# A change to a kernel

A Trainium2 kernel in raw Bass. Each change is traced through the code before it is run; then its result is given, and at the end why.

## The inputs

From the reference program:

~~~python
D_MODEL = 1024
BATCH = 1
SEQ = 256
DEPTH = 2
GRID_W = 64
CTX_LEN = 256
HEAD_DIM = 64
Q_BLOCK = 128
ROPE_THETA = 10000.0
NORM_EPS = 1e-6
GQA_HEADS = 8
GQA_KV_HEADS = 2
NA_HEADS = 4
NA_WIN_R = 8
NA_WIN_C = 16
RWKV_HEADS = 4
RWKV_N = 64
RWKV_W = RWKV_HEADS * RWKV_N
RWKV_DECAY_LORA = 32
RWKV_AAA_LORA = 32
RWKV_GATE_LORA = 64
RWKV_GN_EPS = 64e-5
MLA_HEADS = 4
MLA_Q_LORA = 384
MLA_KV_LORA = 256
MLA_NOPE = 64
MLA_ROPE = 32
MLA_V = 64
N_BRANCH = 4
GQA_W = GQA_HEADS * HEAD_DIM
NA_W = NA_HEADS * HEAD_DIM
MLA_W = MLA_HEADS * MLA_V
BRANCH_WIDTHS = (GQA_W, NA_W, RWKV_W, MLA_W)
MIX_W = GQA_W + NA_W + RWKV_W + MLA_W
IN_SPLITS = (GQA_W, GQA_KV_HEADS * HEAD_DIM, GQA_KV_HEADS * HEAD_DIM, NA_W, NA_W, NA_W,
             RWKV_W, RWKV_W, RWKV_W, MLA_Q_LORA, MLA_KV_LORA, MLA_ROPE, N_BRANCH * D_MODEL)
ALL_PARTS = (0, 1, 2, 3, 4, 5, 6, 7, 8, 9, 10, 11, 12)
KV_PARTS = (1, 2, 4, 5, 7, 8, 10, 11)
DENSE_FF = 2816
N_EXPERTS = 8
TOP_K = 2
EXPERT_FF = 1408
~~~

The reference program's inputs, by name, type and shape:

~~~text
x: float32 [1, 256, 1024]
c: float32 [1, 1024]
ctx: float32 [1, 256, 1024]
c_ctx: float32 [1024]
w_mod: float32 [2, 1024, 6144]
b_mod: float32 [2, 6144]
norm_mix_pre: float32 [2, 1024]
norm_mix_post: float32 [2, 1024]
norm_ffn_pre: float32 [2, 1024]
norm_ffn_post: float32 [2, 1024]
w_in: float32 [2, 1024, 7072]
gqa_q_norm: float32 [2, 64]
gqa_k_norm: float32 [2, 64]
na_rpb: float32 [2, 4, 15, 31]
rwkv_mu_x: float32 [2, 3, 1024]
rwkv_mu_p: float32 [2, 3, 256]
rwkv_w0: float32 [2, 2, 256]
rwkv_w1: float32 [2, 2, 1024, 32]
rwkv_w2: float32 [2, 2, 32, 256]
rwkv_a0: float32 [2, 2, 256]
rwkv_a1: float32 [2, 2, 1024, 32]
rwkv_a2: float32 [2, 2, 32, 256]
rwkv_g1: float32 [2, 2, 1024, 64]
rwkv_g2: float32 [2, 2, 64, 256]
rwkv_k_k: float32 [2, 256]
rwkv_k_a: float32 [2, 256]
rwkv_r_k: float32 [2, 4, 64]
rwkv_ln_w: float32 [2, 256]
rwkv_ln_b: float32 [2, 256]
mla_q_norm: float32 [2, 384]
mla_w_uq: float32 [2, 384, 384]
mla_kv_norm: float32 [2, 256]
mla_w_ukv: float32 [2, 256, 512]
w_branch: float32 [2, 1280, 1024]
w_out: float32 [2, 1024, 1024]
ffn_w_gate: float32 [1, 1024, 2816]
ffn_w_up: float32 [1, 1024, 2816]
ffn_w_down: float32 [1, 2816, 1024]
moe_w_router: float32 [1, 1024, 8]
moe_b_router: float32 [1, 8]
moe_w_gate: float32 [1, 8, 1024, 1408]
moe_w_up: float32 [1, 8, 1024, 1408]
moe_w_down: float32 [1, 8, 1408, 1024]
~~~

## The kernel

This version passes the check below. Parts that the changes do not touch are left out, as marked.

~~~python
import math
from contextlib import ExitStack
import numpy as np
import concourse.bass as bass
from concourse import mybir
F32 = mybir.dt.float32
F16 = mybir.dt.float16
ALU = mybir.AluOpType
ACT = mybir.ActivationFunctionType
AX = mybir.AxisListType
P = 128
D = 1024
SEQ = 256
CTX = 256
TOK = CTX + SEQ
DEPTH = 2
GRID_W = 64
GRID_H = SEQ // GRID_W
KD = D // P
TILES = TOK // P
HEAD = 64
NORM_EPS = 1e-6
GN_EPS = 64e-5
FF = 2816
FFC = FF // P
EXPERTS = 8
EFF = 1408
EFC = EFF // P
CHUNK = 64
LEVELS = 6
DECAY = math.exp(-0.5)
NA_ROWS = 2 * 8 - 1
NA_COLS = 2 * 16 - 1
NEG = -1e30
BRANCH_CHUNKS = (4, 2, 2, 2)
BRANCH_FIRST = (0, 4, 6, 8)
Z_Q, Z_K, Z_NQ, Z_NK, Z_R, Z_RK, Z_RV, Z_LMU, Z_CQ, Z_CKV, Z_KR = 0, 4, 5, 7, 9, 11, 13, 15, 17, 20, 22
Z_CHUNKS = 23
Z_STREAM = ([(Z_Q + i, True) for i in range(4)] + [(Z_K, False)]
# ... lines 40 to 42 left out
SLAB = 8
RING = 4
PARTS = 3
WSCALE = 64.0
UNSCALE = 1.0 / WSCALE
MOD_SLABS = 6 * KD
Z_SLABS = len(Z_STREAM)
Z_EVEN, Z_ODD = (Z_SLABS + 5) // 2, (Z_SLABS + 4) // 2
V_SLABS = 3
MLA_SLABS = 3
MERGE_SLABS = (4 * KD * KD + 10 * KD) // SLAB
OUT_SLABS = KD
FFN_SLABS = 2 * FFC + FFC * KD // SLAB
MOE_SLABS = EXPERTS * (2 * EFC + EFC * KD // SLAB)
LAYER_Z = []
SLABS = 0
for _l in range(DEPTH):
    LAYER_Z.append(SLABS + MOD_SLABS + Z_SLABS + V_SLABS + MLA_SLABS)
    SLABS = LAYER_Z[-1] + MERGE_SLABS + OUT_SLABS + (FFN_SLABS, MOE_SLABS)[_l]
V_BMOD, V_NMPRE, V_NMPOST, V_NFPRE, V_NFPOST = 0, 48, 56, 64, 72
V_MUP, V_QG, V_KG, V_MQ, V_MKV = 80, 86, 87, 88, 91
V_COLS = 93
B_W0, B_A0, B_KK, B_KA, B_RK, B_LNW, B_LNB = 0, 512, 1024, 1280, 1536, 1792, 2048
B_COLS = 2304
C_ID, C_ONES, C_BLK, C_ROT, C_ROTM, C_TRI, C_LEV, C_ROPE, C_EPS, C_LOW, C_FOLD = 0, 128, 256, 384, 512, 640, 1152, 1920, 2944, 2946, 3010
C_COLS = 3012
RW_ORDER = ((0, 1, 2, 3), (1, 0, 3, 2))
CHUNK_ORDER = ((0, 1), (1, 0))
class Steps:
    def __init__(self, eng, sem):
        self.eng, self.sem, self.n = eng, sem, 0
    def did(self, ins):
        ins.then_inc(self.sem, 1)
        self.n += 1
        return ins
    def settle(self):
        if self.n:
            self.eng.wait_ge(self.sem, self.n)
def build(nc, t):
    ctx = ExitStack()
    with ctx:
        def sb(name, cols, dt=F32):
            return ctx.enter_context(nc.sbuf_tensor(name, [P, cols], dt))
        sems = {}
        def S(name):
            if name not in sems:
                sems[name] = ctx.enter_context(nc.semaphore(name))
            return sems[name]
# ... lines 91 to 97 left out
        rkv = sb("rkv", TILES * 768)[:, :].rearrange("p (t c) -> p t c", t=TILES)
        kk = sb("kk", TILES * 256)[:, :].rearrange("p (t c) -> p t c", t=TILES)
        state = sb("state", 3 * 256)[:, :].rearrange("p (s j v) -> p s j v", s=3, j=4)
        lor = sb("lor", 2 * TOK)[:, :].rearrange("p (k t) -> p k t", k=2)
        yr = sb("yr", TILES * 256)[:, :].rearrange("p (t c) -> p t c", t=TILES)
        rows = sb("rows", B_COLS)[:, :]
        lora2 = sb("lora2", 512)[:, :]
# ... lines 105 to 114 left out
        small = sb("small", 108)[:, :]
        bank = [ctx.enter_context(nc.psum_tensor(f"bank{i}", [P, 512], F32))[:, :] for i in range(8)]
        ident = cst[:, C_ID:C_ID + P]
        ones = cst[:, C_ONES:C_ONES + P]
        blk = cst[:, C_BLK:C_BLK + P]
        eps_col = cst[:, C_EPS:C_EPS + 1]
        gn_eps_col = cst[:, C_EPS + 1:C_EPS + 2]
        def tri(i):
            return cst[:, C_TRI + i * P:C_TRI + (i + 1) * P]
        def level(i):
            return cst[:, C_LEV + i * P:C_LEV + (i + 1) * P]
        def rope(i):
            return cst[:, C_ROPE + i * SEQ:C_ROPE + (i + 1) * SEQ]
        zT = arena[:, 0:Z_CHUNKS * TOK].rearrange("p (k t) -> p k t", k=Z_CHUNKS)
        MID = Z_CHUNKS * TOK
        mid = arena[:, MID:MID + KD * TOK].rearrange("p (k t) -> p k t", k=KD)
        VT = MID + KD * TOK
# ... lines 132 to 142 left out
        bias = arena[:, Z_R * TOK:Z_R * TOK + 2048].rearrange("p (j h c) -> p j h c", j=2, h=4)
# ... lines 144 to 147 left out
        at = [0]
        def cut(n):
            at[0] += n
            return arena[:, at[0] - n:at[0]]
        sw, aa, gg, kd, bb, eL, eN, eX, eA, Bd, Be = (cut(512).rearrange("p (d c) -> p d c", d=2) for _ in range(11))
        fmt_flat = cut(2048)
        fmt = fmt_flat.rearrange("p (q a t) -> p q a t", q=4, a=4)
        am = cut(4096).rearrange("p (u a t) -> p u a t", u=8, a=4)
        ct = cut(2048).rearrange("p (s u t) -> p s u t", s=2, u=8)
        Tm = cut(1024).rearrange("p (u t) -> p u t", u=8)
        TT = cut(1024).rearrange("p (u t) -> p u t", u=8)
        Xs = cut(1024).rearrange("p (u t) -> p u t", u=8)
        m1 = cut(512).rearrange("p (q t) -> p q t", q=4)
        gh = cut(1024).rearrange("p (c x q v) -> p c x q v", c=2, x=2, q=4)
        g0, h0 = gh[:, :, 0], gh[:, :, 1]
        ecol = small[:, 100:108]
        assert at[0] <= VT + TILES * 640
        rhs2, nwu = Xs, Tm
        oo = fmt_flat[:, 0:512]
        t1, t2 = eN, Bd
# ... lines 168 to 176 left out
        rt = small[:, 12:]
        def qs(l):
            return slice(0, TOK) if l < DEPTH - 1 else slice(CTX, TOK)
        def segs(l):
            return [(slice(CTX, TOK), 0)] + ([(slice(0, CTX), 1)] if l < DEPTH - 1 else [])
        def qtiles(l):
            return range(TILES) if l < DEPTH - 1 else range(CTX // P, TILES)
        def units(l):
            return [(tt, h) for tt in qtiles(l) for h in range(16)]
        def unit_q(tt, h):
            c = slice(tt * P, (tt + 1) * P)
            if h < 8:
                return zT[64 * (h // 4):64 * (h // 4) + 64, Z_Q + h % 4, c]
            if h < 12:
                return zT[64 * (h % 2):64 * (h % 2) + 64, Z_NQ + (h - 8) // 2, c]
            return mid[:, h - 12, c]
        def unit_keys(tt):
            return CTX if tt < CTX // P else TOK
        def unit_k(tt, h):
            c = slice(0, unit_keys(tt))
            if h < 8:
                return zT[64 * (h // 4):64 * (h // 4) + 64, Z_K, c]
            if h < 12:
                return zT[64 * (h % 2):64 * (h % 2) + 64, Z_NK + (h - 8) // 2, c]
            return mid[:, 4 + h - 12, c]
        def unit_v(h, j):
            col = 64 * (h // 4) if h < 8 else 128 + 64 * (h - 8) if h < 12 else 384 + 64 * (h - 12)
            return vT[:, j, col:col + 64]
        def scores(u):
            return bank[(0, 1, 5)[u % 3]]
        def attended(u):
            return bank[(4, 7, 6)[u % 3]]
        def unit_scale(h):
            return HEAD ** -0.5 if h < 12 else 96 ** -0.5
        NORMS = [([Z_Q + i], blk, HEAD, [V_QG]) for i in range(4)] + [([Z_K], blk, HEAD, [V_KG]),
                 ([Z_CQ + i for i in range(3)], ones, 384, [V_MQ + i for i in range(3)]),
                 ([Z_CKV + i for i in range(2)], ones, 256, [V_MKV + i for i in range(2)])]
        def norm_cols(l, g):
            return qs(l) if g < 4 or g == 5 else slice(0, TOK)
        def rotations(l):
            gq = [(zT[:, Z_Q + i, CTX:TOK], 0) for i in range(4)] + [(zT[:, Z_K, CTX:TOK], 0)]
            return gq + [(zT[:, Z_KR, CTX:TOK], 1)] + [(mid[:, i, CTX:TOK], 1) for i in range(4)]
        T_LAT = CTX // P
        def out_rounds_before(l, j):
            return j if l == 0 else TILES + max(0, j - CTX // P)
        def unit_out(tt, h):
            chunk = h // 2 if h < 12 else 8 + (h - 12) // 2
            return slice(64 * (h % 2), 64 * (h % 2) + 64), chunk, slice(tt * P, (tt + 1) * P)
        def fresh_slab(seen, split, blocks):
            seen[0] += blocks
            first = split[0]
            split[0] = max(first, min((seen[0] - 1) // SLAB + PARTS, SLABS))
            return range(first, split[0])
        def post_out(l, which, m):
            w = qs(l).stop - qs(l).start
            if l % 2 and which:
                return bank[4 + m // 2][:, 256 * (m % 2):256 * (m % 2) + 256]
            return bank[4 + m % 4][:, 0:w]
        def post_bank_free(pe, l, which, m):
            if m >= 4:
                pe.wait_ge(S("po_sq"), KD * (2 * l + which) + m - 3)
# ... lines 238 to 250 left out
        def post_sum(pe, l, which):
            q, pc = qs(l), 2 * l + which
            for k in range(KD):
                pe.wait_ge(S("po_sq"), KD * pc + k + 1)
                ins = pe.matmul(bank[0][:, 0:q.stop - q.start], ones, sqy[:, k, q], start=k == 0, stop=k == KD - 1)
            ins.then_inc(S("po_ss"), 1)
# ... lines 257 to 271 left out
        RQ = 2 * 2
        ROUNDS = TILES
        LAYER_VEC_LOADS = 4
# ... lines 275 to 332 left out
        def _(act):
            A = Steps(act, S("act_steps"))
            def rsqrt(out, src, scale, eps, sem):
                A.did(act.activation(out, src, ACT.Ln, bias=eps, scale=scale))
                A.settle()
                act.activation(out, out, ACT.Exp, scale=-0.5).then_inc(sem, 1)
            seen, high = [0], [0]
            def highs(blocks):
                for c in fresh_slab(seen, high, blocks):
                    act.wait_ge(S(f"slab_in{c % RING}"), 16 * (c // RING + 1))
                    if c >= PARTS:
                        act.wait_ge(S("slab_used"), c - PARTS + 1)
                    act.activation(parts[:, c % PARTS, 0], ring[:, c % RING], ACT.Copy, scale=WSCALE).then_inc(S("split_hi"), 1)
# ... lines 346 to 354 left out
            for l in range(DEPTH):
# ... lines 356 to 429 left out
                U = units(l)
# ... lines 431 to 456 left out
                for j in range(ROUNDS):
                    rr = l * ROUNDS + j
                    out = RW_ORDER[0][j] in qtiles(l)
                    act.wait_ge(S("w_pre"), 2 * rr + 1)
                    act.activation(sw, sw, ACT.Sigmoid).then_inc(S("w_sig"), 1)
                    act.wait_ge(S("w_pre"), 2 * rr + 2)
                    act.activation(aa, aa, ACT.Sigmoid).then_inc(S("w_sig"), 1)
                    act.wait_ge(S("w_mm"), 3 * rr + 3)
                    for d in range(2):
                        ins = act.activation(gg[:, d], bank[4 + d][:, 0:256], ACT.Copy)
                    ins.then_inc(S("gg"), 1)
                    act.wait_ge(S("cum"), rr + 1)
                    for dst, b, s in ((eL, 3, -DECAY), (eN, 3, DECAY), (eX, 4, -DECAY), (eA, 5, -DECAY)):
                        act.activation(dst, bank[b].rearrange("p (d c) -> p d c", d=2), ACT.Exp, scale=s
                                       ).then_inc(S("decays"), 1)
                    for c in range(2):
                        act.activation(ecol[:, 4 * c:4 * c + 4], bank[6 + c][:, 0:4], ACT.Exp, scale=-DECAY).then_inc(S("decays"), 1)
                    for i in range(0, RQ, 2):
                        act.wait_ge(S("fm_tr"), RQ * rr + i + 1)
                        act.activation(fmt[:, i], bank[i].rearrange("p (a t) -> p a t", a=4), ACT.Copy
                                       ).then_inc(S("fm_a"), 1)
# ... lines 478 to 481 left out
                    for lev in range(1, LEVELS):
                        for d in range(2):
                            act.wait_ge(S("x_mm"), 10 * rr + 2 * (lev - 1) + d + 1)
                            if lev > 1:
                                act.wait_ge(S("yt_mm"), 10 * rr + 2 * (lev - 2) + d + 1)
                            act.activation(Xs[:, 4 * d:4 * d + 4], bank[2 + d].rearrange("p (u t) -> p u t", u=4),
                                           ACT.Copy).then_inc(S("x_ev"), 1)
                    act.wait_ge(S("av_mm"), rr + 1)
                    act.activation(rhs2[:, :, 64:128], bank[0].rearrange("p (u c) -> p u c", u=8), ACT.Copy
# ... lines 491 to 496 left out
                    for c in range(2):
                        act.activation(gh[:, c], bank[(5, 1)[c]].rearrange("p (x q v) -> p x q v", x=2, q=4), ACT.Copy
                                       ).then_inc(S("g0_ev"), 1)
                    if out:
                        no = out_rounds_before(l, j)
                        act.wait_ge(S("o_var"), no + 1)
                        A.did(act.activation(rt[:, 16:24], rt[:, 16:24], ACT.Ln, scale=1.0 / HEAD, bias=gn_eps_col))
                        A.settle()
                        act.activation(rt[:, 16:24], rt[:, 16:24], ACT.Exp, scale=-0.5).then_inc(S("o_rs"), 1)
# ... lines 506 to 553 left out
        def _(pe):
            slabs = [0]
            def mm(out, lhsT, rhs, start=True, stop=True, skip=False):
                return pe.matmul(out, lhsT, rhs, start=start, stop=stop, skip_group_check=skip)
            def slab():
                n = slabs[0]
                slabs[0] += 1
                pe.wait_ge(S("split_lo"), n + 1)
                return parts[:, n % PARTS]
            def frees_last(ins):
                if slabs[0] > 1:
                    ins.then_inc(S("slab_used"), 1)
# ... lines 566 to 580 left out
            def by_token(out, x_of, w_of, n):
                for k in range(n):
                    mm(out, x_of(0, k), w_of(0, k), k == 0, False)
                    mm(out, x_of(1, k), w_of(0, k), False, False)
                    ins = mm(out, x_of(0, k), w_of(1, k), False, k == n - 1)
                return ins
# ... lines 587 to 592 left out
            for l in range(DEPTH):
# ... lines 594 to 674 left out
                ROT = 2
# ... lines 676 to 730 left out
                for j in range(ROUNDS):
# ... lines 732 to 734 left out
                    U8 = [(d, h, 4 * d + h, 2 * d + h // 2, slice(64 * (h % 2), 64 * (h % 2) + 64)) for d in range(2) for h in range(4)]
                    def v_of(d, h, rows_=slice(0, P)):
                        return rkv[rows_, tau[d], 512 + 64 * h:576 + 64 * h]
                    if out_rounds_before(l, j):
                        pe.wait_ge(S("o_read"), 2 * out_rounds_before(l, j))
                    for b in range(3):
                        for d in range(2):
                            if b < 2:
                                r0, g, c0, kr = 64 * b + 32 * d, 0, 0, 32
                            else:
                                r0, g, c0, kr = 64 * d, 1, 256, 64
                            ins = mm(bank[2 * b + d][:, 0:256], lor[r0:r0 + kr, g, tau[d] * P:(tau[d] + 1) * P],
                                     lora2[r0:r0 + kr, c0:c0 + 256])
                        ins.then_inc(S("w_mm"), 1)
                    pe.wait_ge(S("w_sig"), 2 * rr + 1)
                    pe.wait_ge(S("w_pre"), 2 * rr + 2)
                    pe.wait_ge(S("gg"), rr + 1)
                    for b, of in ((3, (1, 3)), (4, (0, 2)), (5, (2, 0))):
                        for d in range(2):
                            mm(bank[b][:, 256 * d:256 * d + 256], tri(of[d]), sw[:, d, :])
                    for d in range(2):
                        for hp in range(2):
                            for c in range(2):
                                ins = mm(bank[6 + c][:, 2 * d + hp:2 * d + hp + 1],
                                         sw[64 * c:64 * c + 64, d, P * hp:P * hp + P], ones[64 * c:64 * c + 64, 0:1])
                    ins.then_inc(S("cum"), 1)
# ... lines 761 to 766 left out
                    for d, h, u, qq, hh in U8:
# ... lines 768 to 771 left out
                        elif u == 0:
                            pe.wait_ge(S("decays"), 6 * (rr + 1))
                        b = bank[4 + u % 4]
                        mm(b[:, 0:256], fmt[hh, qq, 2], fmt[hh, qq, 0:2])
                        mm(b[:, 256:512], fmt[hh, qq, 3], fmt[hh, qq, 0:2]).then_inc(S("a_mm"), 1)
                    for d in range(2):
                        pe.wait_ge(S("tt0"), 2 * rr + d + 1)
# ... lines 779 to 799 left out
                    for d, h, u, qq, hh in U8:
# ... lines 801 to 822 left out
                    pe.wait_ge(S("g0_ev"), 2 * (rr + 1))
                    for s in range(2):
                        pe.wait_ge(S("st"), 2 * rr + s + l + 1)
                        for d, h, u, qq, hh in U8:
                            ins = mm(bank[6][hh, 256 * s + 64 * qq:256 * s + 64 * qq + 64], g0[hh, CHUNK_ORDER[d][s], qq],
                                     state[hh, (2 * j + s) % 3, qq])
                        ins.then_inc(S("st_mm"), 1)
                    if out:
                        pe.wait_ge(S("m1"), rr + 1)
                        for d, h, u, qq, hh in U8:
                            o = bank[(7, 3)[h % 2]][:, 64 * qq:64 * qq + 64]
                            mm(o, am[:, u, 3], v_of(d, h), True, False, True)
                            mm(o, am[:, u, 1], nwu[:, u, 64:128], False, False, True)
                            for s in range(2):
                                c = CHUNK_ORDER[d][s]
                                cs = slice(64 * c, 64 * c + 64)
                                ins = mm(o[cs, :], m1[hh, qq, cs], state[hh, (2 * j + s) % 3, qq], False, s == 1, True)
                        ins.then_inc(S("o_mm"), 1)
                yb = TILES * l
                for i, tt in enumerate(qtiles(l)):
# ... lines 843 to 914 left out
        def _(dve):
            V = Steps(dve, S("vec_steps"))
            vs = S("vec_steps")
            def bc(x, *shape):
                return x.broadcast_to(list(shape))
            seen, low = [0], [0]
            def lows(blocks):
                for c in fresh_slab(seen, low, blocks):
                    dve.wait_ge(S("split_hi"), c + 1)
                    dve.scalar_tensor_tensor(out=parts[:, c % PARTS, 1], in0=ring[:, c % RING], scalar=WSCALE, in1=parts[:, c % PARTS, 0],
                                             op0=ALU.mult, op1=ALU.subtract).then_inc(S("split_lo"), 1)
# ... lines 926 to 937 left out
            for l in range(DEPTH):
# ... lines 939 to 1107 left out
                V.did(dve.memset(yr, 0.0))
                dve.memset(state[:, 0], 0.0).then_inc(S("st"), 1)
                for j in range(ROUNDS):
                    rr = l * ROUNDS + j
                    tau = [RW_ORDER[d][j] for d in range(2)]
                    out = RW_ORDER[0][j] in qtiles(l)
                    for b, (dst, row) in enumerate(((sw, B_W0), (aa, B_A0))):
                        dve.wait_ge(S("w_mm"), 3 * rr + b + 1)
                        for d in range(2):
                            ins = dve.tensor_tensor(dst[:, d], bank[2 * b + d][:, 0:256], rows[:, row + 256 * d:row + 256 * d + 256], ALU.add)
                        ins.then_inc(S("w_pre"), 1)
                    dve.wait_ge(S("w_sig"), 2 * rr + 2)
                    ka = rows[:, B_KA:B_KA + 256]
                    V.did(dve.scalar_tensor_tensor(out=kd, in0=aa, scalar=-1.0, in1=bc(ka.unsqueeze(1), P, 2, 256), op0=ALU.add, op1=ALU.mult))
                    for d in range(2):
                        V.did(dve.tensor_tensor(bb[:, d], kk[:, tau[d]], aa[:, d], ALU.mult))
                    V.settle()
                    for d in range(2):
                        V.did(dve.scalar_tensor_tensor(out=kd[:, d], in0=kd[:, d], scalar=1.0, in1=rkv[:, tau[d], 256:512], op0=ALU.add, op1=ALU.mult))
                    V.settle()
                    dve.wait_ge(S("decays"), 6 * (rr + 1))
# ... lines 1129 to 1134 left out
                    dve.tensor_tensor(eA, eA, kd, ALU.mult).then_inc(S("prod_end"), 1)
# ... lines 1136 to 1152 left out
                    for lev in range(1, LEVELS):
                        for d in range(2):
# ... lines 1155 to 1162 left out
                            dve.tensor_tensor(TT[:, half], TT[:, half], bank[6 + d].rearrange("p (u t) -> p u t", u=4),
                                              ALU.subtract).then_inc(S("inv"), 1)
                    dve.wait_ge(S("m1_mm"), rr + 1)
                    dve.tensor_tensor(m1, bank[4].rearrange("p (q t) -> p q t", q=4), fmt[:, :, 1, :], ALU.add).then_inc(S("m1"), 1)
                    dve.wait_ge(S("g0_ev"), 2 * (rr + 1))
                    for s in range(2):
                        dve.wait_ge(S("st"), 2 * rr + s + l + 1)
                        new = state[:, (2 * j + s + 1) % 3]
                        for qq in range(RQ):
                            c = CHUNK_ORDER[qq // 2][s]
                            V.did(dve.scalar_tensor_tensor(out=new[:, qq], in0=state[:, (2 * j + s) % 3, qq],
                                                           scalar=ecol[:, 4 * c + qq:4 * c + qq + 1],
# ... lines 1175 to 1177 left out
                        dve.tensor_tensor(new, new, bank[6][:, 256 * s:256 * s + 256].rearrange("p (q v) -> p q v", q=4),
                                          ALU.add).then_inc(S("st"), 1)
                    if out:
                        no = out_rounds_before(l, j)
                        o3 = oo.rearrange("p (u c) -> p u c", u=8)
                        o2 = oo.rearrange("p (d c) -> p d c", d=2)
                        t13 = t1.rearrange("p d (h c) -> p (d h) c", h=4)
                        t23 = t2.rearrange("p d (h c) -> p (d h) c", h=4)
                        dve.wait_ge(S("o_mm"), no + 1)
                        dve.wait_ge(S("m1"), rr + 1)
                        o4 = oo.rearrange("p (q x c) -> p q x c", q=4, x=2)
                        for x, b in enumerate((7, 3)):
                            dve.tensor_copy(o4[:, :, x, :], bank[b][:, 0:256].rearrange("p (q c) -> p q c", q=4)).then_inc(S("o_read"), 1)
                        dve.wait_ge(S("o_read"), 2 * (no + 1))
                        V.did(dve.tensor_reduce(rt[:, 24:32], o3, AX.X, ALU.add))
                        V.settle()
                        V.did(dve.tensor_scalar(rt[:, 24:32], rt[:, 24:32], 1.0 / HEAD, None, ALU.mult))
                        V.settle()
                        V.did(dve.tensor_tensor(o3, o3, bc(rt[:, 24:32].unsqueeze(2), P, 8, 64), ALU.subtract))
                        V.settle()
                        V.did(dve.tensor_tensor(t13, o3, o3, ALU.mult))
                        V.settle()
                        dve.tensor_reduce(rt[:, 16:24], t13, AX.X, ALU.add).then_inc(S("o_var"), 1)
                        dve.wait_ge(S("o_rs"), no + 1)
                        V.did(dve.tensor_tensor(o3, o3, bc(rt[:, 16:24].unsqueeze(2), P, 8, 64), ALU.mult))
                        for d in range(2):
                            V.did(dve.tensor_tensor(t1[:, d], rkv[:, tau[d], 0:256], kd[:, d], ALU.mult))
                        V.settle()
                        V.did(dve.tensor_tensor(t1, t1, bc(rows[:, B_RK:B_RK + 256].unsqueeze(1), P, 2, 256), ALU.mult))
                        V.did(dve.tensor_tensor(o2, o2, bc(rows[:, B_LNW:B_LNW + 256].unsqueeze(1), P, 2, 256), ALU.mult))
                        V.settle()
                        V.did(dve.tensor_reduce(rt[:, 24:32], t13, AX.X, ALU.add))
                        V.did(dve.tensor_tensor(o2, o2, bc(rows[:, B_LNB:B_LNB + 256].unsqueeze(1), P, 2, 256), ALU.add))
                        V.settle()
                        for d in range(2):
                            V.did(dve.tensor_tensor(t2[:, d].rearrange("p (h c) -> p h c", h=4), rkv[:, tau[d], 512:768].rearrange("p (h c) -> p h c", h=4),
                                                    bc(rt[:, 24 + 4 * d:28 + 4 * d].unsqueeze(2), P, 4, 64), ALU.mult))
                        V.settle()
                        V.did(dve.tensor_tensor(o2, o2, t2, ALU.add))
                        V.settle()
                        V.did(dve.tensor_tensor(o2, o2, gg, ALU.mult))
                        V.settle()
                        for d in range(2):
                            ins = dve.tensor_tensor(yr[:, tau[d]], yr[:, tau[d]], o2[:, d], ALU.add)
                        ins.then_inc(S("yr"), 1)
                        dve.wait_ge(S("yr"), no + 1)
# ... lines 1224 to 1346 left out
    for lev in range(LEVELS):
# ... lines 1348 to 1376 left out
def cut_blocks(w):
    r, c = w.shape
    return w.reshape(r // P, P, c // P, P).transpose(0, 2, 1, 3)
def by_output(w):
    b = cut_blocks(w)
    return b.transpose(1, 0, 2, 3).reshape(-1, P, P)
def columns(v):
    return np.ascontiguousarray(np.asarray(v).reshape(-1, P).T)
def padded(w, c):
    out = np.zeros((w.shape[0], c), w.dtype)
    out[:, :w.shape[1]] = w
    return out
def lay_out(i):
    i = {k: np.asarray(v) for k, v in i.items()}
    blocks, vecs, muxs, rows, lora2s, lws, rpbs = [], [], [], [], [], [], []
# ... lines 1392 to 1395 left out
        part = [w[:, o[n]:o[n + 1]] for n in range(13)]
        heads = part[0].reshape(D, 8, HEAD)[:, [0, 4, 1, 5, 2, 6, 3, 7]].reshape(D, 512)
        kr = np.zeros((D, P), np.float32)
# ... lines 1399 to 1406 left out
        gates, br = cut_blocks(part[12]), cut_blocks(i["w_branch"][l])
# ... lines 1408 to 1444 left out
    wr = np.concatenate([i["moe_w_router"][0].reshape(KD, P, EXPERTS).transpose(1, 0, 2).reshape(P, KD * EXPERTS),
                         np.tile(i["moe_b_router"][0][None, :], (P, 1))], 1)
    return {"w": slabs, "vec": np.concatenate(vecs, 1), "mux": np.stack(muxs), "rows": np.stack(rows), "lora2": np.stack(lora2s), "lw": np.stack(lws),
            "rpb": rpb, "sel": sel, "cst": cst, "x": fm, "c2": c2, "wr": wr}
def program(nc, arrays):
    t = {name: nc.dram_tensor(f"in_{name}", a.shape, mybir.dt.from_np(a.dtype), kind="ExternalInput").ap() for name, a in arrays.items()}
    t["scratch"] = nc.dram_tensor("rel_bias", [DEPTH * 4 * 7, GRID_W * GRID_W], F32, kind="Internal").ap()
    t["out"] = nc.dram_tensor("out_0", [P, KD, SEQ], F32, kind="ExternalOutput").ap()
    build(nc, t)
def kernel(**inputs):
    import concourse.bacc as bacc
    from concourse.bass_utils import run_bass_kernel_spmd as run
    nc = bacc.Bacc("TRN2", target_bir_lowering=False, num_devices=1)
    arrays = {name: np.ascontiguousarray(a) for name, a in lay_out(inputs).items()}
    program(nc, arrays)
    r = run(nc, [{f"in_{name}": a for name, a in arrays.items()}], core_ids=[0])
    got = r.results[0]["out_0"]
    return np.ascontiguousarray(got.transpose(2, 1, 0).reshape(1, SEQ, D))
~~~

## The check

Each version is built for the chip and then run in the instruction-level simulator with its race detector on. The run must end, and the outputs must be finite and agree with the reference within bounds. A version can fail by a data race, a semaphore race, a deadlock, NaN or inf, wrong values, a read of memory that it has not written, or a refusal by the build. The simulator fills memory that was never written with NaN and refuses most reads of bytes that still belong to an earlier tile. The race detector takes semaphore waits and drains, with what follows from them, as order. Queue order serves between TensorE's matmuls and transposes, except in the row-tile case below; on another engine it does not order a compute instruction's write after an earlier compute instruction's read, whatever the distance. It also counts as data races, when nothing orders them, two engines on one PSUM bank and 32-partition quadrant, reads included; two matmuls from different row tiles of one tiling mode into one bank and quadrant; and two Pool instructions in which different Q7 cores both read or both write the same 16 partitions, the cores being counted from each operand's start partition. A wait on an engine's compute instruction covers its earlier compute instructions. Most reads of SBUF or PSUM bytes last written under another tensor's name are refused, padding included.

## Change 1, to the kernel above

~~~diff
--- before.py
+++ after.py
@@ -145,6 +145,7 @@
         probT = arena[:, Z_LMU * TOK:Z_LMU * TOK + 2 * TOK].rearrange("p (s c) -> p s c", s=2)
         prob = arena[:, Z_CQ * TOK:Z_CQ * TOK + 3 * TOK].rearrange("p (s c) -> p s c", s=3)
         nmax, bmax, rsum, rinv = (small[:, 3 * i:3 * i + 3] for i in range(4))
+        rt_ = small[:, 12:]
         at = [0]
         def cut(n):
             at[0] += n
@@ -163,7 +164,8 @@
         ecol = small[:, 100:108]
         assert at[0] <= VT + TILES * 640
         rhs2, nwu = Xs, Tm
-        oo = fmt_flat[:, 0:512]
+        oo = gg.rearrange("p d c -> p (d c)")
+        bonus = rt_[:, 80:88]
         t1, t2 = eN, Bd
         merged = arena[:, 0:KD * TOK].rearrange("p (k t) -> p k t", k=KD)
         m16 = arena[:, 2 * KD * TOK:3 * KD * TOK].bitcast(F16).rearrange("p (x k t) -> p x k t", x=2, k=KD)
@@ -219,6 +221,8 @@
         T_LAT = CTX // P
         def out_rounds_before(l, j):
             return j if l == 0 else TILES + max(0, j - CTX // P)
+        def has_out(l, j):
+            return RW_ORDER[0][j] in qtiles(l)
         def unit_out(tt, h):
             chunk = h // 2 if h < 12 else 8 + (h - 12) // 2
             return slice(64 * (h % 2), 64 * (h % 2) + 64), chunk, slice(tt * P, (tt + 1) * P)
@@ -336,6 +340,15 @@
                 A.did(act.activation(out, src, ACT.Ln, bias=eps, scale=scale))
                 A.settle()
                 act.activation(out, out, ACT.Exp, scale=-0.5).then_inc(sem, 1)
+            def rates(rr):
+                for n, x in enumerate((sw, aa)):
+                    act.wait_ge(S("w_pre"), 2 * rr + n + 1)
+                    act.activation(x, x, ACT.Sigmoid).then_inc(S("w_sig"), 1)
+            def deviation(no):
+                act.wait_ge(S("o_var"), no + 1)
+                A.did(act.activation(rt[:, 16:24], rt[:, 16:24], ACT.Ln, scale=1.0 / HEAD, bias=gn_eps_col))
+                A.settle()
+                act.activation(rt[:, 16:24], rt[:, 16:24], ACT.Exp, scale=-0.5).then_inc(S("o_rs"), 1)
             seen, high = [0], [0]
             def highs(blocks):
                 for c in fresh_slab(seen, high, blocks):
@@ -457,20 +470,13 @@
                 for j in range(ROUNDS):
                     rr = l * ROUNDS + j
                     out = RW_ORDER[0][j] in qtiles(l)
-                    act.wait_ge(S("w_pre"), 2 * rr + 1)
-                    act.activation(sw, sw, ACT.Sigmoid).then_inc(S("w_sig"), 1)
-                    act.wait_ge(S("w_pre"), 2 * rr + 2)
-                    act.activation(aa, aa, ACT.Sigmoid).then_inc(S("w_sig"), 1)
-                    act.wait_ge(S("w_mm"), 3 * rr + 3)
-                    for d in range(2):
-                        ins = act.activation(gg[:, d], bank[4 + d][:, 0:256], ACT.Copy)
-                    ins.then_inc(S("gg"), 1)
+                    if j == 0:
+                        rates(rr)
                     act.wait_ge(S("cum"), rr + 1)
-                    for dst, b, s in ((eL, 3, -DECAY), (eN, 3, DECAY), (eX, 4, -DECAY), (eA, 5, -DECAY)):
+                    for dst, b, s in ((eX, 0, -DECAY), (eL, 5, -DECAY), (eN, 5, DECAY), (eA, 1, -DECAY)):
                         act.activation(dst, bank[b].rearrange("p (d c) -> p d c", d=2), ACT.Exp, scale=s
                                        ).then_inc(S("decays"), 1)
-                    for c in range(2):
-                        act.activation(ecol[:, 4 * c:4 * c + 4], bank[6 + c][:, 0:4], ACT.Exp, scale=-DECAY).then_inc(S("decays"), 1)
+                    act.activation(ecol, bank[2][:, 0:8], ACT.Exp, scale=-DECAY).then_inc(S("decays"), 1)
                     for i in range(0, RQ, 2):
                         act.wait_ge(S("fm_tr"), RQ * rr + i + 1)
                         act.activation(fmt[:, i], bank[i].rearrange("p (a t) -> p a t", a=4), ACT.Copy
@@ -486,6 +492,8 @@
                                 act.wait_ge(S("yt_mm"), 10 * rr + 2 * (lev - 2) + d + 1)
                             act.activation(Xs[:, 4 * d:4 * d + 4], bank[2 + d].rearrange("p (u t) -> p u t", u=4),
                                            ACT.Copy).then_inc(S("x_ev"), 1)
+                        if lev == 3 and j and has_out(l, j - 1):
+                            deviation(out_rounds_before(l, j - 1))
                     act.wait_ge(S("av_mm"), rr + 1)
                     act.activation(rhs2[:, :, 64:128], bank[0].rearrange("p (u c) -> p u c", u=8), ACT.Copy
                                    ).then_inc(S("av_ev"), 1)
@@ -497,12 +505,16 @@
                     for c in range(2):
                         act.activation(gh[:, c], bank[(5, 1)[c]].rearrange("p (x q v) -> p x q v", x=2, q=4), ACT.Copy
                                        ).then_inc(S("g0_ev"), 1)
+                    if j < ROUNDS - 1:
+                        rates(rr + 1)
                     if out:
                         no = out_rounds_before(l, j)
-                        act.wait_ge(S("o_var"), no + 1)
-                        A.did(act.activation(rt[:, 16:24], rt[:, 16:24], ACT.Ln, scale=1.0 / HEAD, bias=gn_eps_col))
-                        A.settle()
-                        act.activation(rt[:, 16:24], rt[:, 16:24], ACT.Exp, scale=-0.5).then_inc(S("o_rs"), 1)
+                        act.wait_ge(S("o_mm"), no + 1)
+                        act.wait_ge(S("yr"), no)
+                        o4 = oo.rearrange("p (q x c) -> p q x c", q=4, x=2)
+                        for x, b in enumerate((7, 3)):
+                            act.activation(o4[:, :, x, :], bank[b][:, 0:256].rearrange("p (q c) -> p q c", q=4), ACT.Copy).then_inc(S("o_read"), 1)
+                deviation(out_rounds_before(l, ROUNDS - 1))
                 for i, tt in enumerate(qtiles(l)):
                     act.wait_ge(S("yr_tr"), (TILES * l if l else 0) + i + 1)
                     act.activation(y16[:, 0, 6:8, tt * P:(tt + 1) * P], bank[i % 2][:, 0:256].rearrange("p (k t) -> p k t", k=2),
@@ -728,6 +740,18 @@
                 pe.wait_ge(S("o_ev"), base + len(U))
                 pe.wait_ge(S("lor_ready"), 2 * (l + 1))
                 pe.wait_ge(S("kk_ready"), l + 1)
+                def rates(j):
+                    for n in range(2):
+                        for d in range(2):
+                            r0 = 64 * n + 32 * d
+                            tile = RW_ORDER[d][j]
+                            ins = mm(bank[(0, 1, 2, 4)[2 * n + d]][:, 0:256], lor[r0:r0 + 32, 0, tile * P:(tile + 1) * P], lora2[r0:r0 + 32, 0:256])
+                        ins.then_inc(S("w_mm"), 1)
+                def gates(j):
+                    for d in range(2):
+                        tile = RW_ORDER[d][j]
+                        ins = mm(bank[d][:, 0:256], lor[64 * d:64 * d + 64, 1, tile * P:(tile + 1) * P], lora2[64 * d:64 * d + 64, 256:512])
+                    ins.then_inc(S("g_mm"), 1)
                 for j in range(ROUNDS):
                     rr = l * ROUNDS + j
                     tau = [RW_ORDER[d][j] for d in range(2)]
@@ -735,29 +759,19 @@
                     U8 = [(d, h, 4 * d + h, 2 * d + h // 2, slice(64 * (h % 2), 64 * (h % 2) + 64)) for d in range(2) for h in range(4)]
                     def v_of(d, h, rows_=slice(0, P)):
                         return rkv[rows_, tau[d], 512 + 64 * h:576 + 64 * h]
+                    if j == 0:
+                        rates(j)
+                    pe.wait_ge(S("w_pre"), 2 * rr + 2)
+                    pe.wait_ge(S("w_sig"), 2 * rr + 1)
+                    for b, of in ((0, (0, 2)), (5, (1, 3)), (1, (2, 0))):
+                        for d in range(2):
+                            mm(bank[b][:, 256 * d:256 * d + 256], tri(of[d]), sw[:, d, :])
+                    for qq in range(RQ):
+                        ins = mm(bank[2][:, 2 * qq:2 * qq + 2], sw[:, qq // 2, P * (qq % 2):P * (qq % 2) + P],
+                                 blk.rearrange("p (c x) -> p c x", c=2)[:, :, 0])
+                    ins.then_inc(S("cum"), 1)
                     if out_rounds_before(l, j):
                         pe.wait_ge(S("o_read"), 2 * out_rounds_before(l, j))
-                    for b in range(3):
-                        for d in range(2):
-                            if b < 2:
-                                r0, g, c0, kr = 64 * b + 32 * d, 0, 0, 32
-                            else:
-                                r0, g, c0, kr = 64 * d, 1, 256, 64
-                            ins = mm(bank[2 * b + d][:, 0:256], lor[r0:r0 + kr, g, tau[d] * P:(tau[d] + 1) * P],
-                                     lora2[r0:r0 + kr, c0:c0 + 256])
-                        ins.then_inc(S("w_mm"), 1)
-                    pe.wait_ge(S("w_sig"), 2 * rr + 1)
-                    pe.wait_ge(S("w_pre"), 2 * rr + 2)
-                    pe.wait_ge(S("gg"), rr + 1)
-                    for b, of in ((3, (1, 3)), (4, (0, 2)), (5, (2, 0))):
-                        for d in range(2):
-                            mm(bank[b][:, 256 * d:256 * d + 256], tri(of[d]), sw[:, d, :])
-                    for d in range(2):
-                        for hp in range(2):
-                            for c in range(2):
-                                ins = mm(bank[6 + c][:, 2 * d + hp:2 * d + hp + 1],
-                                         sw[64 * c:64 * c + 64, d, P * hp:P * hp + P], ones[64 * c:64 * c + 64, 0:1])
-                    ins.then_inc(S("cum"), 1)
                     for d in range(2):
                         pe.wait_ge(S("prod"), 2 * rr + d + 1)
                         for hp in range(2):
@@ -770,7 +784,7 @@
                         if u >= 4:
                             pe.wait_ge(S("am_done"), 8 * rr + u - 3)
                         elif u == 0:
-                            pe.wait_ge(S("decays"), 6 * (rr + 1))
+                            pe.wait_ge(S("decays"), 5 * (rr + 1))
                         b = bank[4 + u % 4]
                         mm(b[:, 0:256], fmt[hh, qq, 2], fmt[hh, qq, 0:2])
                         mm(b[:, 256:512], fmt[hh, qq, 3], fmt[hh, qq, 0:2]).then_inc(S("a_mm"), 1)
@@ -797,6 +811,10 @@
                                     mm(bank[4 + d][:, h * P:(h + 1) * P], TT[:, u], Xs[:, u])
                                 ins = mm(bank[6 + d][:, h * P:(h + 1) * P], Xs[:, u], TT[:, u])
                             ins.then_inc(S("yt_mm"), 1)
+                        if lev == 2 and j and has_out(l, j - 1):
+                            gates(j - 1)
+                    if j and has_out(l, j - 1):
+                        pe.wait_ge(S("g_read"), out_rounds_before(l, j - 1) + 1)
                     for d, h, u, qq, hh in U8:
                         ins = mm(bank[0][:, 64 * u:64 * u + 64], am[:, u, 2], v_of(d, h))
                     ins.then_inc(S("av_mm"), 1)
@@ -820,6 +838,15 @@
                             mm(o, Be[cs, d, 64 * h:64 * h + 64], nwu[cs, u, 64:128], True, False)
                             ins = mm(o, eA[cs, d, 64 * h:64 * h + 64], v_of(d, h, cs), False, True)
                     ins.then_inc(S("g0_mm"), 1)
+                    if j < ROUNDS - 1:
+                        pe.wait_ge(S("m1"), rr + 1)
+                        pe.wait_ge(S("g0_ev"), 2 * (rr + 1))
+                        rates(j + 1)
+                    if out:
+                        for d, h, u, qq, hh in U8:
+                            o = bank[(7, 3)[h % 2]][:, 64 * qq:64 * qq + 64]
+                            mm(o, am[:, u, 3], v_of(d, h), u < 2, False, True)
+                            mm(o, am[:, u, 1], nwu[:, u, 64:128], False, False, True)
                     pe.wait_ge(S("g0_ev"), 2 * (rr + 1))
                     for s in range(2):
                         pe.wait_ge(S("st"), 2 * rr + s + l + 1)
@@ -831,13 +858,12 @@
                         pe.wait_ge(S("m1"), rr + 1)
                         for d, h, u, qq, hh in U8:
                             o = bank[(7, 3)[h % 2]][:, 64 * qq:64 * qq + 64]
-                            mm(o, am[:, u, 3], v_of(d, h), True, False, True)
-                            mm(o, am[:, u, 1], nwu[:, u, 64:128], False, False, True)
                             for s in range(2):
                                 c = CHUNK_ORDER[d][s]
                                 cs = slice(64 * c, 64 * c + 64)
                                 ins = mm(o[cs, :], m1[hh, qq, cs], state[hh, (2 * j + s) % 3, qq], False, s == 1, True)
                         ins.then_inc(S("o_mm"), 1)
+                gates(ROUNDS - 1)
                 yb = TILES * l
                 for i, tt in enumerate(qtiles(l)):
                     if i == 0:
@@ -1107,25 +1133,82 @@
                                           ALU.subtract).then_inc(S("o_ev"), 1)
                 V.did(dve.memset(yr, 0.0))
                 dve.memset(state[:, 0], 0.0).then_inc(S("st"), 1)
+                o3 = oo.rearrange("p (u c) -> p u c", u=8)
+                o2 = oo.rearrange("p (d c) -> p d c", d=2)
+                t13 = t1.rearrange("p d (h c) -> p (d h) c", h=4)
+                def rates(j):
+                    rr = l * ROUNDS + j
+                    for n, (dst, row) in enumerate(((sw, B_W0), (aa, B_A0))):
+                        dve.wait_ge(S("w_mm"), 2 * rr + n + 1)
+                        for d in range(2):
+                            ins = dve.tensor_tensor(dst[:, d], bank[(0, 1, 2, 4)[2 * n + d]][:, 0:256], rows[:, row + 256 * d:row + 256 * d + 256], ALU.add)
+                        ins.then_inc(S("w_pre"), 1)
+                    dve.wait_ge(S("w_sig"), 2 * rr + 2)
+                    if rr:
+                        dve.wait_ge(S("prod_end"), rr)
+                    V.did(dve.scalar_tensor_tensor(out=kd, in0=aa, scalar=-1.0, in1=bc(rows[:, B_KA:B_KA + 256].unsqueeze(1), P, 2, 256),
+                                                   op0=ALU.add, op1=ALU.mult))
+                    for d in range(2):
+                        V.did(dve.tensor_tensor(bb[:, d], kk[:, RW_ORDER[d][j]], aa[:, d], ALU.mult))
+                    V.settle()
+                    for d in range(2):
+                        V.did(dve.scalar_tensor_tensor(out=kd[:, d], in0=kd[:, d], scalar=1.0, in1=rkv[:, RW_ORDER[d][j], 256:512],
+                                                       op0=ALU.add, op1=ALU.mult))
+                    V.settle()
+                def bonus_of(j):
+                    for d in range(2):
+                        V.did(dve.tensor_tensor(t1[:, d], rkv[:, RW_ORDER[d][j], 0:256], kd[:, d], ALU.mult))
+                    V.settle()
+                    V.did(dve.tensor_tensor(t1, t1, bc(rows[:, B_RK:B_RK + 256].unsqueeze(1), P, 2, 256), ALU.mult))
+                    V.settle()
+                    V.did(dve.tensor_reduce(bonus, t13, AX.X, ALU.add))
+                    V.settle()
+                def readout(j, part):
+                    no = out_rounds_before(l, j)
+                    if part == 0:
+                        dve.wait_ge(S("o_read"), 2 * (no + 1))
+                        V.did(dve.tensor_reduce(rt[:, 24:32], o3, AX.X, ALU.add))
+                        V.settle()
+                        V.did(dve.scalar_tensor_tensor(out=o3, in0=bc(rt[:, 24:32].unsqueeze(2), P, 8, 64), scalar=-1.0 / HEAD, in1=o3,
+                                                       op0=ALU.mult, op1=ALU.add))
+                        V.settle()
+                    elif part == 1:
+                        V.did(dve.tensor_tensor(t13, o3, o3, ALU.mult))
+                        V.settle()
+                        dve.tensor_reduce(rt[:, 16:24], t13, AX.X, ALU.add).then_inc(S("o_var"), 1)
+                    elif part == 2:
+                        dve.wait_ge(S("o_rs"), no + 1)
+                        V.did(dve.tensor_tensor(o3, o3, bc(rt[:, 16:24].unsqueeze(2), P, 8, 64), ALU.mult))
+                        V.settle()
+                        V.did(dve.tensor_tensor(o2, o2, bc(rows[:, B_LNW:B_LNW + 256].unsqueeze(1), P, 2, 256), ALU.mult))
+                        for d in range(2):
+                            V.did(dve.tensor_tensor(t2[:, d].rearrange("p (h c) -> p h c", h=4),
+                                                    rkv[:, RW_ORDER[d][j], 512:768].rearrange("p (h c) -> p h c", h=4),
+                                                    bc(bonus[:, 4 * d:4 * d + 4].unsqueeze(2), P, 4, 64), ALU.mult))
+                        V.settle()
+                    elif part == 3:
+                        V.did(dve.tensor_tensor(o2, o2, bc(rows[:, B_LNB:B_LNB + 256].unsqueeze(1), P, 2, 256), ALU.add))
+                        V.settle()
+                        V.did(dve.tensor_tensor(o2, o2, t2, ALU.add))
+                        V.settle()
+                        dve.wait_ge(S("g_mm"), no + 1)
+                        for d in range(2):
+                            ins = dve.tensor_tensor(o2[:, d], o2[:, d], bank[d][:, 0:256], ALU.mult)
+                        ins.then_inc(S("g_read"), 1)
+                    else:
+                        dve.wait_ge(S("g_read"), no + 1)
+                        for d in range(2):
+                            tile = RW_ORDER[d][j]
+                            ins = dve.tensor_tensor(yr[:, tile], yr[:, tile], o2[:, d], ALU.add)
+                        ins.then_inc(S("yr"), 1)
+                        dve.wait_ge(S("yr"), no + 1)
                 for j in range(ROUNDS):
                     rr = l * ROUNDS + j
                     tau = [RW_ORDER[d][j] for d in range(2)]
                     out = RW_ORDER[0][j] in qtiles(l)
-                    for b, (dst, row) in enumerate(((sw, B_W0), (aa, B_A0))):
-                        dve.wait_ge(S("w_mm"), 3 * rr + b + 1)
-                        for d in range(2):
-                            ins = dve.tensor_tensor(dst[:, d], bank[2 * b + d][:, 0:256], rows[:, row + 256 * d:row + 256 * d + 256], ALU.add)
-                        ins.then_inc(S("w_pre"), 1)
-                    dve.wait_ge(S("w_sig"), 2 * rr + 2)
-                    ka = rows[:, B_KA:B_KA + 256]
-                    V.did(dve.scalar_tensor_tensor(out=kd, in0=aa, scalar=-1.0, in1=bc(ka.unsqueeze(1), P, 2, 256), op0=ALU.add, op1=ALU.mult))
-                    for d in range(2):
-                        V.did(dve.tensor_tensor(bb[:, d], kk[:, tau[d]], aa[:, d], ALU.mult))
-                    V.settle()
-                    for d in range(2):
-                        V.did(dve.scalar_tensor_tensor(out=kd[:, d], in0=kd[:, d], scalar=1.0, in1=rkv[:, tau[d], 256:512], op0=ALU.add, op1=ALU.mult))
-                    V.settle()
-                    dve.wait_ge(S("decays"), 6 * (rr + 1))
+                    if j == 0:
+                        rates(j)
+                    dve.wait_ge(S("decays"), 5 * (rr + 1))
                     for d in range(2):
                         dve.tensor_tensor(eX[:, d], eX[:, d], kk[:, tau[d]], ALU.mult)
                         dve.tensor_tensor(eL[:, d], eL[:, d], rkv[:, tau[d], 0:256], ALU.mult)
@@ -1162,8 +1245,14 @@
                                 dve.tensor_tensor(Tm[:, half], Tm[:, half], bank[4 + d].rearrange("p (u t) -> p u t", u=4), ALU.subtract)
                             dve.tensor_tensor(TT[:, half], TT[:, half], bank[6 + d].rearrange("p (u t) -> p u t", u=4),
                                               ALU.subtract).then_inc(S("inv"), 1)
+                        if j and has_out(l, j - 1):
+                            readout(j - 1, lev - 1)
+                    if out:
+                        bonus_of(j)
                     dve.wait_ge(S("m1_mm"), rr + 1)
                     dve.tensor_tensor(m1, bank[4].rearrange("p (q t) -> p q t", q=4), fmt[:, :, 1, :], ALU.add).then_inc(S("m1"), 1)
+                    if j < ROUNDS - 1:
+                        rates(j + 1)
                     dve.wait_ge(S("g0_ev"), 2 * (rr + 1))
                     for s in range(2):
                         dve.wait_ge(S("st"), 2 * rr + s + l + 1)
@@ -1171,56 +1260,14 @@
                         for qq in range(RQ):
                             c = CHUNK_ORDER[qq // 2][s]
                             V.did(dve.scalar_tensor_tensor(out=new[:, qq], in0=state[:, (2 * j + s) % 3, qq],
-                                                           scalar=ecol[:, 4 * c + qq:4 * c + qq + 1],
+                                                           scalar=ecol[:, 2 * qq + c:2 * qq + c + 1],
                                                            in1=h0[:, c, qq], op0=ALU.mult, op1=ALU.add))
                         V.settle()
                         dve.wait_ge(S("st_mm"), 2 * rr + s + 1)
                         dve.tensor_tensor(new, new, bank[6][:, 256 * s:256 * s + 256].rearrange("p (q v) -> p q v", q=4),
                                           ALU.add).then_inc(S("st"), 1)
-                    if out:
-                        no = out_rounds_before(l, j)
-                        o3 = oo.rearrange("p (u c) -> p u c", u=8)
-                        o2 = oo.rearrange("p (d c) -> p d c", d=2)
-                        t13 = t1.rearrange("p d (h c) -> p (d h) c", h=4)
-                        t23 = t2.rearrange("p d (h c) -> p (d h) c", h=4)
-                        dve.wait_ge(S("o_mm"), no + 1)
-                        dve.wait_ge(S("m1"), rr + 1)
-                        o4 = oo.rearrange("p (q x c) -> p q x c", q=4, x=2)
-                        for x, b in enumerate((7, 3)):
-                            dve.tensor_copy(o4[:, :, x, :], bank[b][:, 0:256].rearrange("p (q c) -> p q c", q=4)).then_inc(S("o_read"), 1)
-                        dve.wait_ge(S("o_read"), 2 * (no + 1))
-                        V.did(dve.tensor_reduce(rt[:, 24:32], o3, AX.X, ALU.add))
-                        V.settle()
-                        V.did(dve.tensor_scalar(rt[:, 24:32], rt[:, 24:32], 1.0 / HEAD, None, ALU.mult))
-                        V.settle()
-                        V.did(dve.tensor_tensor(o3, o3, bc(rt[:, 24:32].unsqueeze(2), P, 8, 64), ALU.subtract))
-                        V.settle()
-                        V.did(dve.tensor_tensor(t13, o3, o3, ALU.mult))
-                        V.settle()
-                        dve.tensor_reduce(rt[:, 16:24], t13, AX.X, ALU.add).then_inc(S("o_var"), 1)
-                        dve.wait_ge(S("o_rs"), no + 1)
-                        V.did(dve.tensor_tensor(o3, o3, bc(rt[:, 16:24].unsqueeze(2), P, 8, 64), ALU.mult))
-                        for d in range(2):
-                            V.did(dve.tensor_tensor(t1[:, d], rkv[:, tau[d], 0:256], kd[:, d], ALU.mult))
-                        V.settle()
-                        V.did(dve.tensor_tensor(t1, t1, bc(rows[:, B_RK:B_RK + 256].unsqueeze(1), P, 2, 256), ALU.mult))
-                        V.did(dve.tensor_tensor(o2, o2, bc(rows[:, B_LNW:B_LNW + 256].unsqueeze(1), P, 2, 256), ALU.mult))
-                        V.settle()
-                        V.did(dve.tensor_reduce(rt[:, 24:32], t13, AX.X, ALU.add))
-                        V.did(dve.tensor_tensor(o2, o2, bc(rows[:, B_LNB:B_LNB + 256].unsqueeze(1), P, 2, 256), ALU.add))
-                        V.settle()
-                        for d in range(2):
-                            V.did(dve.tensor_tensor(t2[:, d].rearrange("p (h c) -> p h c", h=4), rkv[:, tau[d], 512:768].rearrange("p (h c) -> p h c", h=4),
-                                                    bc(rt[:, 24 + 4 * d:28 + 4 * d].unsqueeze(2), P, 4, 64), ALU.mult))
-                        V.settle()
-                        V.did(dve.tensor_tensor(o2, o2, t2, ALU.add))
-                        V.settle()
-                        V.did(dve.tensor_tensor(o2, o2, gg, ALU.mult))
-                        V.settle()
-                        for d in range(2):
-                            ins = dve.tensor_tensor(yr[:, tau[d]], yr[:, tau[d]], o2[:, d], ALU.add)
-                        ins.then_inc(S("yr"), 1)
-                        dve.wait_ge(S("yr"), no + 1)
+                for part in range(5):
+                    readout(ROUNDS - 1, part)
                 for i, tt in enumerate(qtiles(l)):
                     dve.wait_ge(S("yr_hi"), TILES * l + i + 1)
                     c = slice(tt * P, (tt + 1) * P)
~~~

### Trace

1. Hunks in order.
 - Names: `oo` moves from `fmt_flat` to `gg`; `bonus` is `small[:, 92:100]`; `has_out` is added.
 - ACT: `rates` and `deviation` helpers. The gate copy is removed. Decays read banks 0, 5, 5, 1, and one `ecol` write reads bank 2, so 5 increments replace 6. `deviation(j-1)` runs at level 3, `rates(rr + 1)` after `g0_ev`, and ACT now copies banks 7 and 3 into `oo`.
 - PE: `rates` uses banks 0, 1, 2, 4; `gates` uses banks 0, 1 with `g_mm`. Cumulative sums go to banks 0, 5, 1 and `ecol` sums to bank 2. Half of the `o` matmuls move earlier, starting only for `u < 2`.
 - DVE: `rates`, `bonus_of` and a five-part `readout`. `rates(j+1)` sits after `m1`, before the state update. `ecol` is indexed `2 * qq + c`.

2. Values of `ecol`. `blk.rearrange(...)[:, :, 0]` takes columns 0 and 64 of `blk`. Its contents are in the left-out constants; its use as a per-64 sum over heads fits ones in two diagonal blocks. Column `2*qq + c` then sums chunk c, which matches the new DVE index. The four matmuls each start in bank 2; the Trainium skill's PSUM page says a start clears bits and not data, so columns already written survive.

3. Written-bits of `o`. u=0 starts bank 7 and u=1 starts bank 3, with 128 output rows each, so all quadrants are cleared once. Later units meet clear bits in their own columns and overwrite, then accumulate. The half-row state matmuls add afterwards. Even h (row tile 0) goes to bank 7 and odd h (row tile 64) to bank 3, so row tiles do not mix.

4. Row tiles in `rates` and `gates`: rows 0, 32, 64, 96 go to banks 0, 1, 2, 4, and rows 0, 64 to banks 0, 1. Each has its own bank.

5. Can `rates(j+1)` on PE overwrite a bank still being read? It waits `m1 >= rr + 1` and `g0_ev >= 2 * (rr + 1)`, which cover earlier DVE and ACT reads. The cumulative sums then wait `w_pre >= 2 * rr + 2`, covering DVE's reads of banks 0, 1, 2, 4. Bank 5 was released by `g0_ev`. Closed.

6. Banks 0 and 1 under `gates`: they are written at level 2, `g_read` follows part 3 at level 4, and PE waits `g_read` before `av` goes into bank 0. For l=0, j=1 the count is 1; the final call at j=3 gives 4. In layer 1, rounds 2 and 3 give 5 and 6. They match `no + 1`.

7. Is there a cycle of waits? In round 0, ACT's `rates(1)` needs `w_pre` 3, from DVE `rates(1)` after `m1`. That needs `w_mm` 3, from PE after `m1` and `g0_ev`, both issued earlier. DVE waits `w_sig` 4, from ACT. In round 1, part 0 waits `o_read` 2, which ACT raised at the end of round 0. `o_var` comes from DVE after level 2, and ACT asks for it after its level-3 copies. Part 2 waits `o_rs` after DVE's level 3. No cycle in the printed lines.

8. `sw`, `aa`, `kd`, `bb` written a round early. `w_mm` 2rr+1 on DVE covers PE's earlier reads of `sw`. `aa` is read by DVE ops that are settled. `kd` and `bb` are guarded by `prod_end >= rr`, and `bonus_of` settles its own read of `kd`. Good on the lines shown.

9. `t1 = eN` and `t2 = Bd` are now written in the middle of round j+1. Their printed use is as products and, apparently, transposes ahead of the levels. Lines 1129 to 1134, 761 to 766 and 801 to 822 are left out, so nothing rests on this. ACT's next write of `eN` follows `cum`, which follows `w_pre`, raised after `bonus_of` settled.

10. `oo` and `state`. ACT waits `yr >= no` before overwriting `oo`, and part 4 raises `yr`. Slot `(2j+3) % 3` equals slot `2j % 3`, read by `o` in round j; DVE part 0 waits `o_read`, which follows `o_mm`, before the next update. Layer 1, rounds 0 and 1, gives no output; there a later PE wait such as `m1_mm` covers the earlier state reads.

11. `ecol` is a single buffer that ACT writes every round and DVE reads in the state update. What orders ACT's write in round j+1 after DVE's reads in round j? Before the change, DVE raised `w_pre` for round j+1 only after its state update; PE waited for it before the cumulative matmuls, and ACT waited `cum`. The change moves `rates(j + 1)`, hence those `w_pre` increments, above `for s in range(2)`. The old chain no longer covers the reads.

12. Search for another chain at l=0, from round 0 to round 1.
 - DVE, s=0: `st >= 1` (the memset), four reads of `ecol`, settle, `st_mm >= 1`, then the add raises `st` to 2.
 - DVE, s=1: `st >= 2`, four more reads through `scalar=ecol[:, 2 * qq + c:2 * qq + c + 1]`, settle, `st_mm >= 2`, then `st` becomes 3.
 - PE: `st >= 1`, matmuls, `st >= 2`, matmuls, `st_mm` 2, the `o` state matmuls, `o_mm` 1. Round 1 then waits `w_pre >= 4` and `w_sig >= 3`, both met before DVE's s=0, and issues the sums with `cum` 2. Nothing on this path needs `st` 3.
 - ACT: `o_mm >= 1`, `yr >= 0`, two copies; round 1 skips `rates` as j is not 0, waits `cum >= 2`, writes `eX`, `eL`, `eN`, `eA`, then `act.activation(ecol, bank[2][:, 0:8], ...)`.
 PE's wait on `st` 3 comes at s=0 of round 1, long after `cum` 2; its `prod` wait also comes after the `cum` increment.

13. Could a later wait save it? ACT has only `cum` between `o_mm` and the `ecol` write, and the hunk prints that stretch whole. `o_mm` proves `st` 2, so the s=0 reads are ordered. The s=1 reads of `ecol` are issued after `st` 2 with no event that ACT or PE awaits before ACT's write. V.settle is DVE waiting on itself. The write and the reads share `small[:, 100:108]`, and with both chunks written at once every s=1 column overlaps. The same holds from round 1 to 2 and 2 to 3, and in layer 1.

14. Bank 6, for comparison: DVE's last add reads it, and its next PE write is `a_mm`, after `prod`, which DVE raises after that add. That one is ordered.

15. Forecast. The build should accept the operands, and no wait cycle shows. The first fault expected is the unordered pair on `ecol`: DVE's s=1 reads in round 0 against ACT's write in round 1. It is missing order on every schedule, so the race detector should report it even if the values come out right.

Verdict before the run: it fails with a data race (chance of passing: 6 in 100).

### Result

The version failed with a data race.

~~~text
RaceCondition: Single-core race (core 0)
WRITE(small) without proper synchronization with prior op READ(small) which is DVE instruction #633, but this WRITE is only synchronized with DVE instructions through #632.
Prior Instruction I-25024 : DVE TensorScalarPtr wait:S[st]>=2 out=[dt.float32@state_set+512:[[768, 128], [1, 64]]] in=[dt.float32@state_set+256:[[768, 128], [1, 64]], dt.float32@small_set+101:[[108, 128], [1, 1]], dt.float32@arena_set+18176:[[18432, 128], [1, 64]]] op0=AluOpType.mult reverse0=False op1=AluOpType.add reverse1=False apply_transpose=False is_tensor_scalar_addr=False is_scalar_tensor_tensor=True is_tensor_tensor_scan=False negate_second_output=False  update:S[vec_steps]++1
Current Instruction I-2458 : ACT Activation out=[dt.float32@small_set+100:[[108, 128], [1, 8]]] in=[dt.float32@bank2_set:[[512, 128], [1, 8]], 0, -0.6065306597126334, 0] func=ActivationFunctionType.Exp  update:S[decays]++1
~~~

## Trying a fix

Steps 11 to 13 found this fault. DVE #633 (I-25024, `wait:S[st]>=2`) reads `small` column 101 at s=1; ACT's I-2458 writes columns 100 to 107 knowing only #632. ACT must wait for `st` through the previous round, right before the `ecol` write.

~~~diff
--- before.py
+++ after.py
@@ -477,4 +477,5 @@
                         act.activation(dst, bank[b].rearrange("p (d c) -> p d c", d=2), ACT.Exp, scale=s
                                        ).then_inc(S("decays"), 1)
+                    act.wait_ge(S("st"), 2 * rr + l + 1)
                     act.activation(ecol, bank[2][:, 0:8], ACT.Exp, scale=-DECAY).then_inc(S("decays"), 1)
                     for i in range(0, RQ, 2):
~~~

At layer 0, round 1, the count is 3, raised by DVE's s=1 add after it settled its `ecol` reads. In round 0 of a layer the memset already meets the count: 1, then 10. That add needs only ACT's earlier `g0_ev` and `w_sig`, so no cycle appears, and later `st` increments follow the counted ones on DVE. The remaining risk is a second race involving `eN`, `Bd` or left-out lines that this report hid. Chance of passing: 84 in 100.

The patched version passed the check.

The run confirms that the added order on `ecol` suffices for the check; the patched version was not run on a chip. The wait cures the fault and gives up only the `ecol` write's unsafe overlap with the state update. A `st` wait on PE before `cum` would also serve, so ACT need not hold it. The forecast's "needs only ACT's earlier `g0_ev` and `w_sig`" is false: DVE also waits `decays`, raised by ACT earlier.

## Why change 1 failed

Conflicting accesses from two engines need order, by the checker's rule; the Trainium skill's overview page also calls unsynchronised concurrent access to the same memory a real hazard. Before the change, `w_pre` for the next round came after the state update, so `w_pre`, then `cum`, protected the single-buffered `ecol`. Values may be wrong on a chip too; whether the accesses meet in time was not run.

The trace in hindsight. The forecast was right, by the true cause. Steps 11 and 12 hold and decide it, as does step 13's conclusion that the s = 1 reads stay unordered.

Step 13's "only `cum`" passes over ACT's `act.wait_ge(S("yr"), no)`, which step 12 lists. It is met at once when `no` is 0. In later output rounds part 4 raises that `yr` before the round's state update, so it does not cover the s = 1 reads.

Steps 9, 10 and 14 rest partly on left-out lines: the product uses of `eN` and `Bd`, who raises `m1_mm`, and who raises `prod`. Step 2 guesses at the contents of `blk`. The patched version passes the check with all of that unchanged, so those doubts close for the simulator only.

To carry over. When a block that raises a semaphore is hoisted above other work on its engine, list the reads and writes that the semaphore also covered by coming after them, and check that each conflicting access on another engine is still ordered after them, by that semaphore or by another chain.
